# A change to a kernel

A Trainium2 kernel in Tile for eight cores. Each change is traced through the code before it is run; then its result is given, and at the end why.

## The inputs

From the reference program:

~~~python
D_MODEL = 2048
BATCH = 1
SEQ = 256
DEPTH = 2
CTX_LEN = 256
GRID_W = 64
EPS = 1e-6
SHORT_CONV = 3
A_DK = 128
A_DV = 128
A_HEADS = D_MODEL // 128
A_QK = A_HEADS * A_DK
A_WIDTH = A_HEADS * A_DV
DN_CHUNK = 64
B_WIDTH = D_MODEL
C_WIDTH = D_MODEL
C_GROUPS = D_MODEL // 128
C_CHUNK = 128
D_WIDTH = D_MODEL
D_GROUPS = 4
D_GW = D_WIDTH // D_GROUPS
POOL_RADII = (1, 2, 4, 8)
N_EVEN = (DEPTH + 1) // 2
N_ODD = DEPTH // 2
QKV_W = 2 * A_QK + A_WIDTH
EVEN_SPLITS = (QKV_W, QKV_W + A_WIDTH, QKV_W + A_WIDTH + 4 * A_HEADS,
               QKV_W + A_WIDTH + 4 * A_HEADS + B_WIDTH,
               QKV_W + A_WIDTH + 4 * A_HEADS + 2 * B_WIDTH,
               QKV_W + A_WIDTH + 4 * A_HEADS + 3 * B_WIDTH)
EVEN_COLS = QKV_W + A_WIDTH + 4 * A_HEADS + 4 * B_WIDTH
ODD_SPLITS = (2 * C_WIDTH, 3 * C_WIDTH, 3 * C_WIDTH + D_WIDTH)
ODD_COLS = 3 * C_WIDTH + 2 * D_WIDTH
kernel_name = 'hybrid_deltanet_shortconv_chunkmlp_pool_prefix_dit'
~~~

The reference program's inputs, by name, type and shape, before any split over the cores:

~~~text
x: bfloat16 [1, 256, 2048]
c: bfloat16 [1, 2048]
ctx: bfloat16 [1, 256, 2048]
c_ctx: bfloat16 [2048]
ada_w: bfloat16 [2, 2048, 6144]
ada_b: bfloat16 [2, 6144]
norm_w: bfloat16 [2, 2048]
e_w_in: bfloat16 [1, 2048, 16448]
e_conv_qkv: bfloat16 [1, 3, 6144]
e_a_log: bfloat16 [1, 2, 16]
e_dt_bias: bfloat16 [1, 2, 16]
e_head_norm: bfloat16 [1, 128]
e_conv_b: bfloat16 [1, 3, 2048]
e_w_out: bfloat16 [1, 4096, 2048]
o_w_in: bfloat16 [1, 2048, 10240]
o_ln_w: bfloat16 [1, 2048]
o_ln_b: bfloat16 [1, 2048]
o_w_s: bfloat16 [1, 16, 128, 128]
o_b_s: bfloat16 [1, 16, 128]
o_pool_w: bfloat16 [1, 4, 512, 512]
o_pool_scale: bfloat16 [1, 2048]
o_w_out: bfloat16 [1, 4096, 2048]
final_norm_w: bfloat16 [2048]
~~~

## The kernel

This version passes the check below. Parts that the changes do not touch are left out, as marked.

~~~python
import numpy as np
import ml_dtypes
import concourse.bass as bass
from concourse import mybir
BF = mybir.dt.bfloat16
F32 = mybir.dt.float32
ALU = mybir.AluOpType
ACT = mybir.ActivationFunctionType
AX = mybir.AxisListType
EPS = 1e-6
G8 = [list(range(8))]
RADII = (1, 2, 4, 8)
def dbg(*a):
    pass
def input_shard_spec():
    s = ("core_a", "core_b", "hbm")
    return {
        "e_w_out": (None, None, s),
        "o_w_out": (None, None, s),
        "norm_w": (None, s),
        "final_norm_w": (s,),
        "o_pool_scale": (None, s),
# ... lines 23 to 28 left out
def make_consts():
# ... lines 30 to 32 left out
    same = half[:, None] == half[None, :]
# ... lines 34 to 36 left out
    c["bones"] = same
    c["ident"] = np.eye(128)
    c["id64"] = (p[:, None] % 64) == np.arange(64)[None, :]
    c["hlo"] = np.broadcast_to((half == 0)[:, None], (128, 128))
# ... lines 41 to 49 left out
    for b in (1, 2, 4, 8, 16, 32):
        off = (j // (2 * b) == i // (2 * b)) & (j // b != i // b)
        c["lv%d" % b] = -2.0 * off
    c["ones"] = np.ones((128, 128))
    return c
def kernel(tc, ins, outs):
    nc = tc.nc
    V, A, P, T = nc.vector, nc.scalar, nc.gpsimd, nc.tensor
    import contextlib
    es = contextlib.ExitStack()
    with es:
        sb = es.enter_context(tc.tile_pool(name="sb", bufs=1))
        pp = es.enter_context(tc.tile_pool(name="pp", bufs=1, space=bass.MemoryType.PSUM))
        gd = contextlib.ExitStack()
        pre = contextlib.ExitStack()
        cur = [sb]
        def tl(shape, dt, name, tag=None, bufs=1, pool=None):
            return (pool or cur[0]).tile(shape, dt, name=name, tag=tag or name, bufs=bufs)
        SLOT = {"ada0_0": 0, "ada0_1": 1, "w_k": 3, "w_v": 4, "w_q": 5, "ada0_2": 6, "ada1_0": 7, "ada1_1": 0, "ada1_2": 1, "w_cg": 2,
                "w_hb": 6, "w_bg": 7, "w_zb": 0, "w_za": 1, "wo01": 3, "wo00": 4, "w_vo": 5, "w_po0": 2, "w_po1": 6, "w_zd": 7, "w_uo": 0,
                "w_zc": 1, "wo11": 3, "wo10": 4}
        def w8(name, ncol=256):
            return sb.tile([128, 16, ncol], BF, name=name, tag="W8_%d" % SLOT[name])
        def ps(tag="m", bufs=5, dt=F32):
            n = 512 if dt == F32 else 1024
            return pp.tile([128, n], dt, name="ps_" + tag, tag="ps_" + tag, bufs=bufs)
        def w(shape, dt, tag, bufs=2):
            return cur[0].tile(shape, dt, name=tag, tag=tag, bufs=bufs)
        lab = [""]
        pl = {}
        def rec(i_):
            pl.setdefault(lab[0], []).append(i_)
            return i_
        def mm(*a, **k):
            return rec(T.matmul(*a, **k))
        def tr(*a, **k):
            return rec(T.transpose(*a, **k))
        mh = tl([128, 1], F32, "mh")
        V.memset(mh[:], -0.5)
        def rpow(ap):
            return P.tensor_tensor(ap, ap, mh[0:ap.shape[0], :].to_broadcast(list(ap.shape)), ALU.pow)
        tw = tl([128, 1], F32, "tw")
# ... lines 92 to 95 left out
        def after(a, b, sync=True):
            cls = mybir.DependencyClass.Sync if sync else mybir.DependencyClass.NoSync
            tc.add_manual_dep(a.ins, b.ins.name, mybir.DependencyInfo(cls, mybir.DependencyReason.DATA), reason="load order")
        def bulk(out, in_):
            i_ = dma(out=out, in_=in_)
            if bulkq:
                after(i_, bulkq[-1], False)
            if len(bulkq) >= 3:
                after(i_, bulkq[-3])
            bulkq.append(i_)
            return i_
# ... lines 107 to 114 left out
        off, n = {}, 0
        for k_ in names:
            off[k_] = (n, cm[k_].shape[1])
            n += cm[k_].shape[1]
        nf = off["id64"][0] + 64
        carr = np.concatenate([np.asarray(cm[k_], np.float32) for k_ in names], axis=1).astype(ml_dtypes.bfloat16)
        cd = nc.inline_tensor(carr, name="consts_bf")
        cb = tl([128, n], BF, "cb")
        vrc = tl([64, 128], BF, "vrc")
        V.memset(vrc[:], 0.0)
        dma2(out=vrc[0:16, :], in_=ins["c"][0].rearrange("(t p) -> t p", p=128))
        dma2(out=vrc[16:32, :], in_=ins["c_ctx"].rearrange("(t p) -> t p", p=128))
        dma(out=cb[:, 0:nf], in_=cd[:, 0:nf])
        for t in (0, 1):
            for hf in (0, 1):
# ... lines 130 to 133 left out
        xo_ = sb.tile([64, 2048], BF, name="xown", tag="W8_2")
# ... lines 135 to 138 left out
        def load_x(i):
            src = ins["x"][0] if i < 2 else ins["ctx"][0]
            return dma(out=xs[i], in_=src[(i % 2) * 128:(i % 2) * 128 + 128, :])
        load_x(0)
        load_x(1)
        load_x(2)
        cf = tl([128, nf], F32, "cf")
        P.tensor_copy(cf[:], cb[:, 0:nf])
        def C(name):
            o, ww = off[name]
            return cb[:, o:o + ww]
        def CF(name):
            o, ww = off[name]
            return cf[:, o:o + ww]
# ... lines 153 to 177 left out
        W = {}
        def load_w(name, src, coff, ncol=256, pieces=2):
            t_ = w8("w_" + name) if ncol == 256 else tl([128, 16, ncol], BF, "w_" + name)
            for hf in range(pieces):
                kk = 16 // pieces
                bulk(out=t_[:, hf * kk:hf * kk + kk, :], in_=src[:, hf * kk:hf * kk + kk, coff])
            W[name] = t_
        def transpose_rows(src, name, pool=None):
            pt = ps("m", dt=BF)
            tr(pt[:, 0:64], src[:], C("ident")[0:64, 0:64])
            o = tl([128, 64], F32, name, pool=pool)
            V.tensor_copy(o[:], pt[:, 0:64])
            return o
        vc = transpose_rows(vrc, "vc")
        cur[0] = pre.enter_context(tc.tile_pool(name="pre", bufs=1))
        th = w([128, 32], F32, "c_th")
        A.activation(th[:], vc[:, 0:32], ACT.Tanh, scale=0.5)
        V.scalar_tensor_tensor(th[:], th[:], 1.0, vc[:, 0:32], ALU.add, ALU.mult)
        cT = tl([128, 2, 2, 16], BF, "cT", pool=sb)
        V.tensor_scalar(th[:], th[:], 0.5, None, ALU.mult)
        V.tensor_copy(cT[:, 0].rearrange("p a b -> p (a b)"), th[:])
        V.tensor_tensor(cT[:, 1].rearrange("p a b -> p (a b)"), th[:], cT[:, 0].rearrange("p a b -> p (a b)"), ALU.subtract)
        def mod_mm(out, wt, hh, ncol):
            for k in range(16):
                mm(out, lhsT=wt[:, k, hh * 128:hh * 128 + 128], rhs=cT[:, :, 0:ncol, k], start=(k == 0), stop=(k == 15))
        v0 = transpose_rows(vr0, "v0", sb)
        pay0 = tl([128, 2, 4], F32, "pay0", pool=sb)
        pm = ps("m")
        for t in (0, 1):
# ... lines 207 to 213 left out
        payi = V.scalar_tensor_tensor(pay0[:, :, 0:2], ms_[:, 2:4, 0:2], 1.0, v0[:, 44:46].unsqueeze(2).to_broadcast([128, 2, 2]), ALU.add, ALU.mult)
        mods = tl([128, 8, 8], F32, "mods", pool=sb)
        with tc.collective(replica_groups=G8, shared_outs=[mods[:]], sems=1) as cc:
            inc = cc.remote_dma_broadcast_einops(mods[:], pay0[:].rearrange("p a b -> p (a b)"), remote_sem=cc.sems[0], repeat="R p f -> S p R f")
# ... lines 218 to 220 left out
        after(dma(out=wab[:], in_=win[:, :, 8192:8256]), payi)
# ... lines 222 to 234 left out
        load_w("v", win, bass.ds(own + offs["v"], 256))
        hTa = tl([128, 16, 512], BF, "hT", pool=sb)
        hT = [hTa[:, k, :] for k in range(16)]
        ssq = tl([128, 5], F32, "ssq")
        rst = tl([128, 5], F32, "rst")
        junk = tl([128, 2048], BF, "junk")
        junk2 = tl([128, 2048], BF, "junk2")
        x32 = tl([64, 2048], F32, "x32")
        for i in (4, 0, 1, 2, 3):
            xi, np_ = (xo_[:], 64) if i == 4 else (xs[i], 128)
            if i in (0, 2):
                V.scalar_tensor_tensor(junk2[0:np_], xi, 1.0, xi, ALU.mult, ALU.mult, accum_out=ssq[0:np_, i:i + 1])
            else:
                A.activation(junk[0:np_], xi, ACT.Square, accum_out=ssq[0:np_, i:i + 1])
            rc_ = rst[0:np_, i:i + 1]
            p1_ = P.tensor_scalar(rc_, ssq[0:np_, i:i + 1], 1.0 / 2048, EPS, ALU.mult, ALU.add)
            if i != 4:
                after(p1_, p2_, False)
            p2_ = rpow(rc_)
            if i == 4:
                A.activation(x32[:], xi, ACT.Copy, scale=rc_)
            else:
                V.tensor_scalar(xi, xi, rc_, None, ALU.mult)
        onesf = tl([128, 128], F32, "onesf", pool=sb)
        V.memset(onesf[:], 1.0)
        md = mods[:].rearrange("p r (h c) -> p (r h) c", h=2)
        def h_cols(ks):
            for k in ks:
                pt = ps("m", dt=BF) if k % 3 else ps("acc", 2, BF)
                for i in range(4):
                    tr(pt[:, i * 128:i * 128 + 128], xs[i][:, k * 128:k * 128 + 128], C("ident"))
                for s_ in (0, 1):
                    o_ = hT[k][:, s_ * 256:s_ * 256 + 256]
                    if s_ == 0 or k % 8 == 3:
                        V.tensor_scalar(o_, pt[:, s_ * 256:s_ * 256 + 256], md[:, k, s_:s_ + 1], md[:, k, 2 + s_:3 + s_], ALU.mult, ALU.add)
                    else:
                        A.activation(o_, pt[:, s_ * 256:s_ * 256 + 256], ACT.Identity, scale=md[:, k, s_:s_ + 1], bias=md[:, k, 2 + s_:3 + s_])
        h32 = tl([128, 16, 64], F32, "h32")
        lab[0] = "x32"
        for q in (0, 1):
            pt = ps("m")
            for kk in range(8):
                tr(pt[:, kk * 64:kk * 64 + 64], x32[:, (q * 8 + kk) * 128:(q * 8 + kk) * 128 + 128], CF("ident")[0:64, 0:64])
            hv = h32[:, q * 8:q * 8 + 8, :].rearrange("p k (s t) -> p k s t", s=2)
            V.tensor_tensor(hv, pt[:].rearrange("p (k s t) -> p k s t", k=8, s=2), md[:, q * 8:q * 8 + 8, 0:2].unsqueeze(3).to_broadcast([128, 8, 2, 32]), ALU.mult)
            P.tensor_tensor(hv, hv, md[:, q * 8:q * 8 + 8, 2:4].unsqueeze(3).to_broadcast([128, 8, 2, 32]), ALU.add)
        wab32 = tl([128, 16, 64], F32, "wab32")
        P.tensor_copy(wab32[:], wab[:])
        pab = ps("m")
        for k in range(16):
            if k % 8 == 0:
                lab[0] = "hT%d" % (k // 8)
                h_cols(range(k // 8 * 3, k // 8 * 3 + 3))
                if k == 0:
                    lab[0] = "v1"
                    v1 = transpose_rows(vr1, "v1", sb)
                lab[0] = "pab%d" % (k // 8)
            mm(pab[0:64, 0:64], lhsT=wab32[:, k, :], rhs=h32[:, k, :], start=(k == 0), stop=(k == 15))
        pay_ab = tl([128, 64], F32, "pay_ab", pool=sb)
        V.memset(pay_ab[:], 0.0)
        abi = V.tensor_scalar(pay_ab[0:64, :], pab[0:64, 0:64], v1[0:64, 27:28], None, ALU.add)
        def gather(src, shape, dt, name, tag=None, bufs=1, pool=None):
            g = (pool or sb).tile([128, 8] + shape, dt, name=name, tag=tag or name, bufs=bufs)
            nd = "abc"[:len(shape)]
            pat = "R p %s -> S p R %s" % (" ".join(nd), " ".join(nd))
            with tc.collective(replica_groups=G8, shared_outs=[g[:]], sems=1) as cc:
                inc_ = cc.remote_dma_broadcast_einops(g[:], src, remote_sem=cc.sems[0], repeat=pat)
                cc.wait_inc(cc.sems[0], inc_, acquire=[g[:]])
            return g
        lab[0] = "pc"
        pc = ps("m")
        pcv = pc[:, 0:8].rearrange("p (n c) -> p n c", n=2)
        alog = tl([64, 64], F32, "alog", pool=sb)
        V.tensor_copy(alog[:], v1[0:64, 28:29].to_broadcast([64, 64]))
        for par in (0, 1):
            for d in (0, 1):
                hf = par if d == 0 else 1 - par
                mm(pcv[hf * 64:hf * 64 + 64, par, :], lhsT=alog[:], rhs=selt[:, d * 4:d * 4 + 4], start=True, stop=True)
        coef = tl([128, 2, 4], F32, "coef", pool=sb)
        A.activation(coef[:].rearrange("p a b -> p (a b)"), pc[:, 0:8], ACT.Exp)
        ncoef = tl([128, 2, 4], F32, "ncoef", pool=sb)
        V.tensor_scalar(ncoef[:], coef[:], -1.0, None, ALU.mult)
        kp = tl([8, 256], F32, "kp", pool=sb)
        V.memset(kp[:], 1.0)
        V.memset(kp[:, ::16], 0.0)
        kp4 = tl([8, 16], F32, "kp4", pool=sb)
        V.memset(kp4[:], 1.0)
        V.memset(kp4[:, ::4], 0.0)
        AB = gather(pay_ab[:], [64], F32, "AB")
        lab[0] = "hT2"
        h_cols(range(6, 16))
        lab[0] = ""
        dbg("hT", hTa[:])
        pre.close()
        cur[0] = gd.enter_context(tc.tile_pool(name="gd", bufs=1, reuse_waits="tile"))
        mms = []
        def inproj(wt, cols, ntok, tag="acc", bufs=2):
            p_ = ps(tag, bufs)
            m_ = cols.stop - cols.start
            for k in range(16):
                mms.append(mm(p_[0:m_, 0:ntok], lhsT=wt[:, k, cols], rhs=hT[k][:, 0:ntok], start=(k == 0), stop=(k == 15)))
            return p_
        def conv3(src, ntok, taps, tag, eng=V):
            acc = w([128, ntok], F32, tag)
            A.activation(acc[:], src[:, 0:ntok], ACT.Copy, scale=taps[1])
            segs = [(0, 4, 64)] + ([(256, 1, 256)] if ntok == 512 else [])
            for o_, r_, l_ in segs:
                sv = src[:, o_:o_ + r_ * l_].rearrange("p (r l) -> p r l", r=r_)
                av = acc[:, o_:o_ + r_ * l_].rearrange("p (r l) -> p r l", r=r_)
                eng.scalar_tensor_tensor(av[:, :, 1:], sv[:, :, :-1], taps[0], av[:, :, 1:], ALU.mult, ALU.add)
                eng.scalar_tensor_tensor(av[:, :, :-1], sv[:, :, 1:], taps[2], av[:, :, :-1], ALU.mult, ALU.add)
            return acc
        def conv3p(src, ntok, taps, tag):
            acc = tl([128, ntok], F32, tag, "vts")
            A.activation(acc[:], src[:, 0:ntok], ACT.Copy, scale=taps[1])
            sh_ = [tl([128, ntok], F32, "csh%d" % q, ("AT", "kts")[q]) for q in (0, 1)]
            for q in (0, 1):
                A.activation(sh_[q][:], src[:, 0:ntok], ACT.Copy, scale=taps[2 * q])
            for o_, r_, l_ in [(0, 4, 64)] + ([(256, 1, 256)] if ntok == 512 else []):
                av, s0, s1 = [t_[:, o_:o_ + r_ * l_].rearrange("p (r l) -> p r l", r=r_) for t_ in (acc, sh_[0], sh_[1])]
                P.tensor_tensor(av[:, :, 1:], s0[:, :, :-1], av[:, :, 1:], ALU.add)
                P.tensor_tensor(av[:, :, :-1], s1[:, :, 1:], av[:, :, :-1], ALU.add)
            return acc
        def silu2(out, src, ntok, tag):
            t_ = w([128, ntok], F32, tag, 1)
            A.activation(t_[:], src, ACT.Tanh, scale=0.5)
            V.scalar_tensor_tensor(out, t_[:], 1.0, src, ALU.add, ALU.mult)
        def project(nm, idx, h, ntok):
            p_ = inproj(W[nm], slice(h * 128, h * 128 + 128), ntok)
            taps = [v1[:, jt * 6 + idx * 2 + h:jt * 6 + idx * 2 + h + 1] for jt in range(3)]
            acc = conv3p(p_, ntok, taps, "caccp") if nm == "v" else conv3(p_, ntok, taps, "cacc%d" % ntok)
            s2 = tl([128, ntok], BF, "s2%s%d" % (nm, h))
            silu2(s2[:], acc[:], ntok, "cth%d" % ntok)
            return s2
        def inv_norm(srcs, ntok, scale, name):
            nt = ntok // 128
            pq = ps("m")
            for h in (0, 1):
                sq = w([128, ntok], BF, "sq%d" % ntok, 1)
                A.activation(sq[:], srcs[h][:], ACT.Square)
                for t in range(nt):
                    mm(pq[:, t * 2 + h:t * 2 + h + 1], lhsT=sq[:, t * 128:t * 128 + 128], rhs=C("ones")[:, 0:1], start=True, stop=True)
            rn = tl([128, nt, 2], F32, name)
            rf = rn[:].rearrange("p a b -> p (a b)")
            V.tensor_scalar(rf, pq[:, 0:nt * 2], scale, 4 * EPS * scale, ALU.mult, ALU.add)
            rpow(rf)
            return rn
        BASE = (256, 0)
        def chunk(n, d):
            s, m = n // 4, n % 4
            c_ = m if d == 0 else 3 - m
            return BASE[s] + 64 * c_, c_, c_ % 2
        HS = (slice(0, 64), slice(64, 128))
        MSEL = (slice(0, 4, 3), slice(1, 3))
        ab = tl([64, 2, 8, 32], F32, "ab", "dg", 2)
        for s in (0, 1):
            A.copy(ab[:, s], AB[0:64, :, s * 32:s * 32 + 32])
        ab = ab[:].rearrange("p s r t -> p (s r t)")
        ada02 = w8("ada0_2")
        after(bulk(out=ada02[:], in_=ada_v[0][:, :, bass.ds(own + 4096, 256)]), abi)
        after(dma(out=cb[:, nf:], in_=cd[:, nf:]), abi)
        def load_wo(src, name):
            v_ = src.rearrange("(k p) c -> p k c", p=128)
            t_ = [None, None]
            for hf in (1, 0):
                t_[hf] = w8("%s%d" % (name, hf))
                for q in (0, 1):
                    bulk(out=t_[hf][:, q * 8:q * 8 + 8, :], in_=v_[:, hf * 16 + q * 8:hf * 16 + q * 8 + 8, :])
            return t_
        ada1 = []
        for t in range(3):
            ada1.append(w8("ada1_%d" % t))
            bulk(out=ada1[t][:], in_=ada_v[1][:, :, bass.ds(own + 2048 * t, 256)])
        for nm in ("q", "cg", "hb", "bg", "zb", "za"):
            load_w(nm, win, bass.ds(own + offs[nm], 256))
        wo0 = load_wo(ins["e_w_out"][0], "wo0")
        xo = tl([128, 2, 256], BF, "xo", pool=sb)
        dma(out=xo[:], in_=ins["x"][0].rearrange("(t p) c -> p t c", p=128)[:, :, bass.ds(own, 256)])
        owin = ins["o_w_in"][0].rearrange("(k p) c -> p k c", p=128)
        dma(out=bmt[:], in_=bmd[bass.ds(pid, 1), :, :].rearrange("a p c -> (a p) c"))
        dma(out=rct[:], in_=rcd[bass.ds(pid, 1), :].to_broadcast([128, 256]))
        load_w("vo", owin, bass.ds(own + 2048, 256))
        pg0 = pid - pid % 2
        load_w("po0", owin, bass.ds(pg0 * 256 + 6144, 256))
        load_w("po1", owin, bass.ds(pg0 * 256 + 6400, 256))
        load_w("zd", owin, bass.ds(own + 8192, 256))
        load_w("uo", owin, bass.ds(own, 256))
        load_w("zc", owin, bass.ds(own + 4096, 256))
        pw_ = tl([128, 4, 256], BF, "pw_", pool=sb)
        pwflat = ins["o_pool_w"][0].rearrange("g (k p) c -> p g k c", p=128)
        dma(out=pw_[:], in_=pwflat[:, bass.ds(pid // 2, 1), :, bass.ds((pid % 2) * 256, 256)].rearrange("p g k c -> p (g k) c"))
        ws = tl([128, 2, 128], BF, "ws", pool=sb)
        dma(out=ws[:], in_=ins["o_w_s"][0].rearrange("g p q -> p g q"))
        bs = tl([1, 256], BF, "bs", pool=sb)
        dma(out=bs[:], in_=ins["o_b_s"][0:1].rearrange("a g q -> a (g q)"))
        lnb = tl([1, 256], BF, "lnb", pool=sb)
        dma(out=lnb[:], in_=ins["o_ln_b"][0:1])
        fnw = tl([128, 256], BF, "fnw", pool=sb)
        dma(out=fnw[:], in_=ins["final_norm_w"].rearrange("(a c) -> a c", a=1).to_broadcast([128, 256]))
        lab[0] = "py"
        py = ps("m")
        pyv = py[:, 0:32].rearrange("p (n c) -> p n c", n=8)
        for n_ in range(8):
            for d in (0, 1):
                t0, _, hf = chunk(n_, d)
                lastsel = mm(pyv[hf * 64:hf * 64 + 64, n_, :], lhsT=ab[:, t0:t0 + 64], rhs=selt[:, d * 4:d * 4 + 4], start=True, stop=True)
        yv = tl([128, 32], F32, "yv")
        V.tensor_copy(yv[:], py[:, 0:32])
        ny = tl([128, 32], F32, "ny")
        V.scalar_tensor_tensor(ny[:], yv[:], -1.0, yv[:], ALU.mult, ALU.min)
# ... lines 445 to 467 left out
        dbg("yv", yv[:])
        lab[0] = "pgt"
        pgt = ps("m")
        for par in (0, 1):
            mm(pgt[0:8, par * 128:par * 128 + 128], lhsT=gbc[:, par].rearrange("p a b -> p (a b)"), rhs=CF("ident"), start=True, stop=True)
        pgs = pgt[0:8, 0:256].rearrange("p (a b) -> p a b", a=4)
        X = tl([8, 4, 64], F32, "scanx")
        V.tensor_copy(X[:, 0::3, :], pgs[:, 0::3, :])
        V.tensor_copy(X[:, 1:3, :], pgs[:, 1:3, ::-1])
        Xf = X[:].rearrange("p a b -> p (a b)")
        V.tensor_tensor_scan(Xf, kp[:], Xf, 0.0, ALU.mult, ALU.add)
        Xb = X[:].rearrange("p a (b c) -> p (a b) c", c=16)
        bo = tl([8, 16], F32, "scanb")
        V.tensor_copy(bo[:], Xb[:, :, 15])
        V.tensor_tensor_scan(bo[:], kp4[:], bo[:], 0.0, ALU.mult, ALU.add)
        V.tensor_tensor(X[:, :, 16:].rearrange("p a (b c) -> p a b c", c=16), X[:, :, 16:].rearrange("p a (b c) -> p a b c", c=16),
                        bo[:].rearrange("p (a b) -> p a b", a=4)[:, :, 0:3].unsqueeze(3).to_broadcast([8, 4, 3, 16]), ALU.add)
# ... lines 485 to 488 left out
        V.tensor_tensor(Xo[:, 1], tot.to_broadcast([8, 4, 64]), Xo[:, 0], ALU.subtract)
        lab[0] = "pg0"
        pg = ps("m")
        pgv = pg[:, 0:64].rearrange("p (q n h) -> p q n h", q=4, n=8)
        for par in (0, 1):
            for qi in (0, 1):
                if qi == 0:
                    mm(pgv[:, qi, par::2, :], lhsT=Xo[:, qi, 2 * par:2 * par + 2, :].rearrange("p a b -> p (a b)"), rhs=CF("ident")[0:8, 0:8], start=True, stop=True)
        gg = tl([128, 4, 8, 2], F32, "gg")
        V.tensor_copy(gg[:, 0].rearrange("p n h -> p (n h)"), pg[:, 0:16])
        def cols8(ap):
            return ap.rearrange("p n h -> p (n h)").unsqueeze(2).to_broadcast([128, 8, 64])
        def diag(ap, dt, name, tag, eng=V):
            o = tl([128, 8, 64], dt, name, tag, 2)
            eng.tensor_tensor(o[:], CF("id64").unsqueeze(1).to_broadcast([128, 8, 64]), cols8(ap), ALU.mult)
            return o
        def v8(ap):
            return ap[:].rearrange("p (a b) -> p a b", a=8)
        Es = []
        for st_ in (0, 1):
            n0 = st_ * 4
            gcs = gg[:, 0, n0:n0 + 4, :]
            dg = diag(gcs, F32, "dg%d" % st_, "dg", P if st_ else V)
            lab[0] = "pe%d" % st_
            pe = ps("m")
            mm(pe[:].rearrange("p (a b) -> p a b", a=2), lhsT=C("ident"), rhs=C("mneg").unsqueeze(1).to_broadcast([128, 2, 256]), start=True, stop=False)
            mm(pe[:], lhsT=CF("bones"), rhs=dg[:].rearrange("p a b -> p (a b)"), start=False, stop=True)
            df = w([128, 8, 64], F32, "df", 1)
            V.tensor_tensor(df[:], v8(pe), cols8(gcs), ALU.subtract)
            e_ = tl([128, 8, 64], BF, "E%d" % st_)
            A.activation(e_[:], df[:], ACT.Exp)
            Es.append(e_)
        lab[0] = "k"
        kT = [project("k", 1, h, 512) for h in (0, 1)]
        lab[0] = "rk"
        rkn = inv_norm(kT, 512, 1.0, "rkn")
        rkp = tl([128, 8, 2], F32, "rkp")
        for hf in (0, 1):
            for q in (0, 1):
                tlx = q if hf == 0 else 1 - q
                V.tensor_copy(rkp[HS[hf]].rearrange("p (s m) h -> p s m h", s=2)[:, :, MSEL[q], :],
                              rkn[HS[hf]].rearrange("p (s t) h -> p s t h", s=2)[:, ::-1, tlx, :].unsqueeze(2).to_broadcast([64, 2, 2, 2]))
        sc_ = tl([128, 4, 8, 2], F32, "sc_")
        A.activation(sc_[:, 2], gb[:, :, 2:4], ACT.Exp)
        V.tensor_scalar(sc_[:, 2], sc_[:, 2], 0.5, None, ALU.mult)
        V.tensor_tensor(sc_[:, 3], sc_[:, 2], rkp[:], ALU.mult)
        GB = []
        for st_ in (0, 1):
            n0 = st_ * 4
            lab[0] = "pG%d" % st_
            pG = ps("m")
            pGv = pG[:].rearrange("p (m h i) -> p m h i", m=4, h=2)
            for m in range(4):
                for h in (0, 1):
                    for d in (0, 1):
                        t0, _, hf = chunk(n0 + m, d)
                        mm(pGv[HS[hf], m, h, :], lhsT=kT[h][:, t0:t0 + 64], rhs=kT[h][:, t0:t0 + 64], start=True, stop=True)
            N = tl([128, 8, 64], BF, "N%d" % st_)
            V.tensor_tensor(N[:], v8(pG), cols8(rkp[:, n0:n0 + 4, :]), ALU.mult)
            GB.append(N)
        for st_ in (0, 1):
            N = GB[st_]
            dgb = diag(sc_[:, 3, st_ * 4:st_ * 4 + 4, :], BF, "dgb%d" % st_, "dgb")
            lab[0] = "pB%d" % st_
            pB = ps("m")
            mm(pB[:], lhsT=C("bones"), rhs=dgb[:].rearrange("p a b -> p (a b)"), start=True, stop=True)
            V.tensor_tensor(N[:], v8(pB), N[:], ALU.mult)
        Ns = []
        for st_ in (0, 1):
            V.tensor_tensor(GB[st_][:], GB[st_][:], Es[st_][:], ALU.mult)
            Ns.append(GB[st_])
        P.tensor_tensor(Es[1][:], Es[1][:], cols8(rkp[:, 4:8, :]), ALU.mult)
        lab[0] = "pgr"
        pg = ps("m")
        pgv = pg[:, 0:64].rearrange("p (q n h) -> p q n h", q=4, n=8)
        for par in (0, 1):
            for qi in (0, 1):
                if qi:
                    mm(pgv[:, qi, par::2, :], lhsT=Xo[:, qi, 2 * par:2 * par + 2, :].rearrange("p a b -> p (a b)"), rhs=CF("ident")[0:8, 0:8], start=True, stop=True)
                mm(pgv[:, 2 + qi, par::2, :], lhsT=X[:, 2 * par + qi, 63:64].to_broadcast([8, 128]), rhs=CF("ident")[0:8, 0:8], start=True, stop=True)
        V.tensor_copy(gg[:, 1:4].rearrange("p q n h -> p (q n h)"), pg[:, 16:64])
        dbg("gg", gg[:])
        lab[0] = "init"
        NL = [{}, {}]
        RT = [None, None]
        idb = C("id64").unsqueeze(1).to_broadcast([128, 8, 64])
        LV = (1, 2, 4, 8, 16, 32)
        for b in LV:
            for s in (0, 1):
                NL[s][b] = tl([128, 8, 64], BF, "NL%d_%d" % (b, s))
                (V if b <= 2 else P).tensor_tensor(NL[s][b][:], Ns[s][:], C("lv%d" % b).unsqueeze(1).to_broadcast([128, 8, 64]), ALU.mult)
        for s in (0, 1):
            rt = w([128, 8, 2, 64], BF, "RT%d" % s)
            V.tensor_tensor(rt[:, :, 0, :], NL[s][1][:], idb, ALU.add)
            pU = ps("m")
            for pr in range(8):
                for hs in HS:
                    mm(pU[hs, pr * 64:pr * 64 + 64], lhsT=NL[s][1][hs, pr, :], rhs=C("id64")[hs, :], start=True, stop=True)
            V.tensor_tensor(rt[:, :, 1, :], v8(pU), idb, ALU.add)
            RT[s] = rt
        sb0 = tl([128, 8, 2], F32, "sb0")
        V.tensor_tensor(sb0[:], gg[:, 0], gb[:, :, 2:4], ALU.add)
        A.activation(sc_[:, 0], sb0[:], ACT.Exp)
        A.activation(sc_[:, 1], gg[:, 1], ACT.Exp)
        V.tensor_tensor(sc_[:, 0:2], sc_[:, 0:2], rkp[:].unsqueeze(1).to_broadcast([128, 2, 8, 2]), ALU.mult)
        egc = tl([128, 4, 2], F32, "egc")
        A.activation(egc[:], gg[:, 0, 4:8], ACT.Exp)
        egh = tl([128, 2, 8, 2], F32, "egh")
        A.activation(egh[:], gg[:, 2:4], ACT.Exp)
        egl = tl([128, 8, 2, 2], F32, "egl")
        for d in (0, 1):
            V.tensor_copy(egl[:, 0::2, d, :], egh[:, d, 0::2, :])
            V.tensor_copy(egl[:, 1::2, d, :], egh[:, 1 - d, 1::2, :])
        lab[0] = "v"
        vT = [project("v", 2, h, 512) for h in (0, 1)]
        lab[0] = ""
        k_, v_ = pl["k"], pl["v"]
        seq = []
        for g_ in ("x32", "hT0", "v1", "pab0", "hT1", "pab1", "pc", "hT2", k_[:3], "py", k_[3:16], "pgt", k_[16:25], "pg0", k_[25:], "pe0", "pe1", v_[:16],
                   "rk", "pG0", "pG1", v_[16:24], "pB0", "pB1", "pgr", v_[24:]):
            seq += pl[g_] if isinstance(g_, str) else g_
        for a_, b_ in zip(seq, seq[1:]):
            after(b_, a_, False)
        pm = ps("m")
        MW = [ada02] + ada1
        for t in range(4):
            for hh in (0, 1):
                mod_mm(pm[:, (t * 2 + hh) * 2:(t * 2 + hh) * 2 + 2], MW[t], hh, 1)
        mc = tl([128, 8, 2], F32, "mc", pool=sb)
        V.tensor_copy(mc[:].rearrange("p a b -> p (a b)"), pm[:, 0:16])
        mcol = tl([128, 8], F32, "mcol", pool=sb)
        V.tensor_tensor(mcol[:], mc[:, :, 0], mc[:, :, 1], ALU.add)
        V.tensor_tensor(mcol[:], mcol[:], v0[:, 36:44], ALU.add)
        V.scalar_tensor_tensor(mcol[:, 4:6], mcol[:, 4:6], 1.0, v0[:, 46:48], ALU.add, ALU.mult)
        gt0, sh1, a1, gt1 = [[mcol[:, t * 2 + hh:t * 2 + hh + 1] for hh in (0, 1)] for t in range(4)]
        kts = tl([128, 8, 128], BF, "kts")
        vts = tl([128, 8, 128], BF, "vts")
        for src, dst in ((kT, kts), (vT, vts)):
            pt = ps("m", dt=BF)
            for t in range(4):
                for h in (0, 1):
                    tr(pt[:, t * 256 + h * 128:t * 256 + h * 128 + 128], src[h][:, t * 128:t * 128 + 128], C("ident"))
            A.copy(dst[:].rearrange("p a b -> p (a b)"), pt[:])
        qT = [project("q", 0, h, 256) for h in (0, 1)]
        rqn = inv_norm(qT, 256, 128.0, "rqn")
        rqp = tl([128, 4, 2], F32, "rqp")
        for hf in (0, 1):
            for q in (0, 1):
                tlx = q if hf == 0 else 1 - q
                V.tensor_copy(rqp[HS[hf], MSEL[q], :], rqn[HS[hf], tlx, :].unsqueeze(1).to_broadcast([64, 2, 2]))
        Ru, Rw = [None, None], [None, None]
        Us = {}
        chain = []
        def pe_chain(first, last):
            if chain:
                after(first, chain[-1], False)
            chain.append(last)
        def stage_u(s, b):
            rt = RT[s]
            pU = ps("m")
            ii = []
            for pr in range(8):
                for hs in HS:
                    ii.append(mm(pU[hs, pr * 64:pr * 64 + 64], lhsT=NL[s][b][hs, pr, :], rhs=rt[hs, pr, 1, :], start=True, stop=True))
            pe_chain(ii[0], ii[-1])
            U = w([128, 8, 64], BF, "U%d" % s, 1)
            A.copy(U[:].rearrange("p a b -> p (a b)"), pU[:])
            Us[s] = U
        def stage_r(s, b):
# ... lines 658 to 660 left out
            if b == 32:
                pR = ps("m")
                ii.append(mm(v8(pR), lhsT=C("ident"), rhs=rt[:, :, 0, :], start=True, stop=True))
                for pr in range(8):
                    for hs in HS:
# ... lines 666 to 668 left out
                Rw[s] = tl([128, 8, 64], BF, "Rw%d" % s)
                V.tensor_tensor(Ru[s][:], v8(pR), cols8(sc_[:, 2, n0:n0 + 4, :]), ALU.mult)
                V.tensor_tensor(Rw[s][:], v8(pR), cols8(sc_[:, 0, n0:n0 + 4, :]), ALU.mult)
                return
            rn = w([128, 8, 2, 64], BF, "RT%d" % s)
            for q in (1, 0):
                pR = ps("m")
                if q:
                    ii.append(mm(pR[:], lhsT=C("ident"), rhs=rt[:, q * 4:q * 4 + 4].rearrange("p a b c -> p (a b c)"), start=True, stop=True))
                kw = dict(start=False, stop=True, skip_group_check=True) if q else dict(start=True, stop=True)
                for pi in range(4):
                    pr = q * 4 + pi
                    for hs in HS:
                        ii.append(mm(pR[hs, pi * 128:pi * 128 + 64], lhsT=U[hs, pr, :], rhs=rt[hs, pr, 0, :], **kw))
                        ii.append(mm(pR[hs, pi * 128 + 64:pi * 128 + 128], lhsT=rt[hs, pr, 0, :], rhs=U[hs, pr, :], **kw))
                dst = rn[:, q * 4:q * 4 + 4].rearrange("p a b c -> p (a b c)")
                if q:
                    A.copy(dst, pR[:])
                else:
                    V.tensor_tensor(dst, pR[:], rt[:, 0:4].rearrange("p a b c -> p (a b c)"), ALU.add)
            pe_chain(ii[0], ii[-1])
            RT[s] = rn
        prev = None
        for b in LV[1:]:
# ... lines 693 to 701 left out
        for m in range(4):
            for h in (0, 1):
                for d in (0, 1):
                    t0, _, hf = chunk(4 + m, d)
                    mm(pQv[HS[hf], m, h, :], lhsT=kT[h][:, t0:t0 + 64], rhs=qT[h][:, t0:t0 + 64], start=True, stop=True)
        dgq = diag(rqp[:], BF, "dgq", "dgb")
        V.tensor_tensor(Es[1][:], v8(pQ), Es[1][:], ALU.mult)
        pB = ps("m")
        mm(pB[:], lhsT=C("bones"), rhs=dgq[:].rearrange("p a b -> p (a b)"), start=True, stop=True)
        AT = tl([128, 4, 2, 2, 64], BF, "AT")
# ... lines 712 to 717 left out
        V.tensor_tensor(egc[:], egc[:], rqp[:], ALU.mult)
        dge = diag(egc[:], BF, "dge", "dgb")
        qg = []
        for hf, cn in ((0, "hlo"), (1, "hhi")):
# ... lines 722 to 725 left out
            for q in (0, 1):
                c_ = (0, 2)[q] if hf == 0 else (3, 1)[q]
                for h in (0, 1):
                    V.tensor_tensor(o[:, MSEL[q], h, :], pv[:, MSEL[q], h, :], qT[h][:, c_ * 64:c_ * 64 + 64].unsqueeze(1).to_broadcast([128, 2, 64]), ALU.mult)
            qg.append(o)
        wTn = []
        for hf in (0, 1):
            pw = ps("m")
            for m in range(4):
                d = 0 if m % 2 == hf else 1
                t0, c_, _ = chunk(4 + m, d)
                for h in (0, 1):
# ... lines 738 to 743 left out
        po = ps("o", 1)
        mm(po[:], lhsT=C("ident"), rhs=zer[:].to_broadcast([128, 512]), start=True, stop=True)
        pov = po[:].rearrange("p (h c i) -> p h c i", h=2, c=4)
        kw = dict(start=False, stop=True, skip_group_check=True)
        def x_step(m):
            n_ = 4 + m
            Sx = S[n_ - 1]
            p1 = ps("m")
            for d in (0, 1):
                t0, c_, hf = chunk(n_, d)
                ti = c_ // 2
                for h in (0, 1):
# ... lines 756 to 759 left out
            for h in (0, 1):
                for d in (0, 1):
                    t0, c_, hf = chunk(n_, d)
                    mm(pov[:, h, c_, :], lhsT=Sx[d][:, h, :], rhs=qg[hf][:, m, h, :], **kw)
                mm(pov[:, h, (MSEL[0] if m in (0, 3) else MSEL[1]), :], lhsT=vn[:, h, :], rhs=AT[:, m, h], **kw)
        PT, Qm = [], []
        for n_ in range(7):
            s, m = n_ // 4, n_ % 4
            pu = ps("m")
            puv = pu[:].rearrange("p (h a c) -> p h a c", h=2, a=2)
            for d in (0, 1):
                t0, c_, hf = chunk(n_, d)
                ti = (1 - s) * 2 + c_ // 2
                for h in (0, 1):
                    mm(puv[HS[hf], h, 0, :], lhsT=Ru[s][HS[hf], m * 2 + h, :], rhs=vts[HS[hf], ti * 2 + h, :], start=True, stop=True)
                    if n_:
                        mm(puv[HS[hf], h, 1, :], lhsT=Rw[s][HS[hf], m * 2 + h, :], rhs=kts[HS[hf], ti * 2 + h, :], start=True, stop=True)
            na = 2 if n_ else 1
            uw = w([128, 2, 2, 128], BF, "uw", 3)
            for h in (0, 1):
                A.mul(uw[:, h, 0:na, :], puv[:, h, 0:na, :], sc_[:, 1, n_, h:h + 1])
            qn, pn = [None, None], [None, None]
            for d in (0, 1):
                t0, c_, hf = chunk(n_, d)
                ti = (1 - s) * 2 + c_ // 2
                pq = ps("m")
                pqv = pq[:].rearrange("p (h a c) -> p h a c", h=2, a=2)
                for h in (0, 1):
                    mm(pqv[:, h, 0, :], lhsT=kts[HS[hf], ti * 2 + h, :], rhs=uw[HS[hf], h, 0, :], start=True, stop=True)
                    if n_:
                        mm(pqv[:, h, 1, :], lhsT=uw[HS[hf], h, 1, :], rhs=kts[HS[hf], ti * 2 + h, :], start=True, stop=True)
                qn[d] = tl([128, 2, 128], BF, "Q%d_%d" % (n_, d), "Q%d" % d, 5)
                (A.copy if d else V.tensor_copy)(qn[d][:], pqv[:, :, 0, :])
                if n_:
                    pn[d] = tl([128, 2, 128], BF, "P%d_%d" % (n_, d), "P%d" % d, 4)
                    P.tensor_tensor(pn[d][:], C("ident").unsqueeze(1).to_broadcast([128, 2, 128]), egl[:, n_, d, :].unsqueeze(2).to_broadcast([128, 2, 128]), ALU.mult)
                    V.tensor_tensor(pn[d][:], pn[d][:], pqv[:, :, 1, :], ALU.subtract)
            PT.append(pn)
            Qm.append(qn)
        S = [list(Qm[0])]
        for n_ in range(1, 7):
            sn = []
            for d in (0, 1):
                p_ = ps("m")
                for h in (0, 1):
                    mm(p_[:, h * 128:h * 128 + 128], lhsT=PT[n_][d][:, h, :], rhs=S[-1][d][:, h, :], start=True, stop=True)
                o = tl([128, 2, 128], BF, "S%d_%d" % (n_, d), "S%d" % d, 5)
                V.tensor_tensor(o[:].rearrange("p h c -> p (h c)"), p_[:, 0:256], Qm[n_][d][:].rearrange("p h c -> p (h c)"), ALU.add)
                sn.append(o)
            S.append(sn)
            if n_ >= 3:
                x_step(n_ - 3)
        yb = tl([128, 2, 256], BF, "yb")
        za2 = []
        for h in (0, 1):
            cols = slice(h * 128, h * 128 + 128)
            pc_ = inproj(W["cg"], cols, 256)
            cs = w([128, 256], F32, "cs", 1)
            A.copy(cs[:], pc_[:, 0:256])
            ph = inproj(W["hb"], cols, 256)
            ch = w([128, 256], F32, "ch", 1)
            V.tensor_tensor(ch[:], ph[:, 0:256], cs[:], ALU.mult)
            taps = [v1[:, 18 + 2 * jt + h:19 + 2 * jt + h] for jt in range(3)]
            acc = conv3(ch, 256, taps, "cacc256")
            pb = inproj(W["bg"], cols, 256)
# ... lines 825 to 829 left out
        for h in (0, 1):
            pz = inproj(W["za"], slice(h * 128, h * 128 + 128), 256)
            z2 = tl([128, 256], F32, "za2%d" % h)
            silu2(z2[:], pz[:, 0:256], 256, "cth256")
            V.tensor_scalar(z2[:], z2[:], 0.5, v1[:, 24:25], ALU.mult, ALU.mult)
            za2.append(z2)
        dbg("yb", yb[:])
        YB = gather(yb[:].rearrange("p a b -> p (a b)"), [512], BF, "YB", "G8", 2)
        sqo = w([128, 512], BF, "sq512", 1)
        A.activation(sqo[:], po[:], ACT.Square)
        pq = ps("m")
        for q in range(4):
            mm(pq[:, q:q + 1], lhsT=sqo[:, q * 128:q * 128 + 128], rhs=C("ones")[:, 0:1], start=True, stop=True)
        ro = tl([128, 4], F32, "ro")
        V.tensor_scalar(ro[:], pq[:, 0:4], 1.0 / 128, EPS, ALU.mult, ALU.add)
        rpow(ro[:])
        dro = tl([128, 4, 128], BF, "dro", "dgb", 2)
        for q in range(4):
            V.tensor_scalar(dro[:, q, :], C("ident"), ro[:, q:q + 1], None, ALU.mult)
# ... lines 849 to 856 left out
        YO = gather(yo[:], [512], BF, "YO", "G8", 2)
        gd.close()
        cur[0] = es.enter_context(tc.tile_pool(name="l1", bufs=1, reuse_waits="tile"))
# ... lines 860 to 869 left out
        HB = []
        def split(dst, src):
            V.tensor_copy(dst[:, :, 0], src)
            V.tensor_tensor(dst[:, :, 1], src, dst[:, :, 0], ALU.subtract)
# ... lines 874 to 897 left out
            V.tensor_scalar(dr[:, t, :], CF("ident"), r1[:, t:t + 1], None, ALU.mult)
# ... lines 899 to 902 left out
        KO = list(range(0, 16, 2)) + list(range(1, 16, 2))
        def hb(k, sl):
            return HB[k % 2][:, k // 2, sl]
        def tform(wt, h, name):
            p_ = ps("acc", 2)
            for i, k in enumerate(KO):
                mm(p_[:, 0:257], lhsT=wt[:, k, h * 128:h * 128 + 128], rhs=hb(k, slice(0, 257)), start=(i == 0), stop=(i == 15))
            o = w([128, 257], F32, name)
            V.tensor_tensor(o[:, 0:256], p_[:, 0:256], rrep[:], ALU.mult)
            V.tensor_copy(o[:, 256:257], p_[:, 256:257])
            return o
# ... lines 914 to 926 left out
        ST = gather(st[:], [4], F32, "ST")
# ... lines 928 to 937 left out
        def silu2b(o):
            hb_ = w([128, 1], F32, "hb_")
            V.tensor_scalar(hb_[:], o[:, 256:257], 0.5, None, ALU.mult)
            t_ = w([128, 256], F32, "cth256", 1)
            A.activation(t_[:], o[:, 0:256], ACT.Tanh, scale=0.5, bias=hb_[:])
            V.tensor_scalar(o[:, 0:256], o[:, 0:256], o[:, 256:257], None, ALU.add)
            V.scalar_tensor_tensor(o[:, 0:256], t_[:], 1.0, o[:, 0:256], ALU.add, ALU.mult)
            return o[:, 0:256]
# ... lines 946 to 962 left out
        YD = gather(yd[:], [512], BF, "YD", "G8", 2)
# ... lines 964 to 1009 left out
        YC = gather(yc[:], [512], BF, "YC", "G8", 2)
# ... lines 1011 to 1018 left out
            V.tensor_scalar(dg1[:, e, :], CF("ident"), gt1[e], None, ALU.mult)
# ... lines 1020 to 1039 left out
        FB = gather(pay2[:], [520], BF, "FB", "GH", 1, cur[0])
# ... lines 1041 to 1049 left out
~~~

## The check

Each version is built for the chip and then run in the instruction-level simulator with its race detector on. The run must end, and the outputs must be finite and agree with the reference within bounds. A version can fail by a data race, a semaphore race, a deadlock, NaN or inf, wrong values, a read of memory that it has not written, or a refusal by the build. The simulator fills memory that was never written with NaN and refuses most reads of bytes that still belong to an earlier tile. Tile gives a tile its slot at its first write; tiles of one tag take their slots in the order in which the code first writes them, while other ready work may be reordered; a deadlock over slots is found when the kernel is built.

## Change 1, to the kernel above

~~~diff
--- before.py
+++ after.py
@@ -269,6 +269,14 @@
                         V.tensor_scalar(o_, pt[:, s_ * 256:s_ * 256 + 256], md[:, k, s_:s_ + 1], md[:, k, 2 + s_:3 + s_], ALU.mult, ALU.add)
                     else:
                         A.activation(o_, pt[:, s_ * 256:s_ * 256 + 256], ACT.Identity, scale=md[:, k, s_:s_ + 1], bias=md[:, k, 2 + s_:3 + s_])
+        pwm = ps("o", 1)
+        def warm(label, n_):
+            l_, lab[0] = lab[0], label
+            for _ in range(n_):
+                mm(pwm[:, 0:nf], lhsT=C("ident"), rhs=cb[:, 0:nf], start=True, stop=True)
+            lab[0] = l_
+        warm("w0", 20)
+        warm("w1", 8)
         h32 = tl([128, 16, 64], F32, "h32")
         lab[0] = "x32"
         for q in (0, 1):
@@ -369,15 +377,15 @@
         def inv_norm(srcs, ntok, scale, name):
             nt = ntok // 128
             pq = ps("m")
+            rn = tl([128, 2, nt], F32, name)
             for h in (0, 1):
                 sq = w([128, ntok], BF, "sq%d" % ntok, 1)
                 A.activation(sq[:], srcs[h][:], ACT.Square)
                 for t in range(nt):
-                    mm(pq[:, t * 2 + h:t * 2 + h + 1], lhsT=sq[:, t * 128:t * 128 + 128], rhs=C("ones")[:, 0:1], start=True, stop=True)
-            rn = tl([128, nt, 2], F32, name)
-            rf = rn[:].rearrange("p a b -> p (a b)")
-            V.tensor_scalar(rf, pq[:, 0:nt * 2], scale, 4 * EPS * scale, ALU.mult, ALU.add)
-            rpow(rf)
+                    mm(pq[:, h * nt + t:h * nt + t + 1], lhsT=sq[:, t * 128:t * 128 + 128], rhs=C("ones")[:, 0:1], start=True, stop=True)
+                V.tensor_scalar(rn[:, h, :], pq[:, h * nt:h * nt + nt], scale, 4 * EPS * scale, ALU.mult, ALU.add)
+                rpow(rn[:, h, :])
+            rn = rn[:].rearrange("p h t -> p t h")
             return rn
         BASE = (256, 0)
         def chunk(n, d):
@@ -388,7 +396,7 @@
         MSEL = (slice(0, 4, 3), slice(1, 3))
         ab = tl([64, 2, 8, 32], F32, "ab", "dg", 2)
         for s in (0, 1):
-            A.copy(ab[:, s], AB[0:64, :, s * 32:s * 32 + 32])
+            P.tensor_copy(ab[:, s], AB[0:64, :, s * 32:s * 32 + 32])
         ab = ab[:].rearrange("p s r t -> p (s r t)")
         ada02 = w8("ada0_2")
         after(bulk(out=ada02[:], in_=ada_v[0][:, :, bass.ds(own + 4096, 256)]), abi)
@@ -548,7 +556,7 @@
             GB.append(N)
         for st_ in (0, 1):
             N = GB[st_]
-            dgb = diag(sc_[:, 3, st_ * 4:st_ * 4 + 4, :], BF, "dgb%d" % st_, "dgb")
+            dgb = diag(sc_[:, 3, st_ * 4:st_ * 4 + 4, :], BF, "dgb%d" % st_, "dgb", P if st_ else V)
             lab[0] = "pB%d" % st_
             pB = ps("m")
             mm(pB[:], lhsT=C("bones"), rhs=dgb[:].rearrange("p a b -> p (a b)"), start=True, stop=True)
@@ -604,7 +612,7 @@
         lab[0] = ""
         k_, v_ = pl["k"], pl["v"]
         seq = []
-        for g_ in ("x32", "hT0", "v1", "pab0", "hT1", "pab1", "pc", "hT2", k_[:3], "py", k_[3:16], "pgt", k_[16:25], "pg0", k_[25:], "pe0", "pe1", v_[:16],
+        for g_ in ("w0", "x32", "w1", "hT0", "v1", "pab0", "hT1", "pab1", "hT2", "pc", k_[:3], "py", k_[3:16], "pgt", k_[16:25], "pg0", k_[25:], "pe0", "pe1", v_[:16],
                    "rk", "pG0", "pG1", v_[16:24], "pB0", "pB1", "pgr", v_[24:]):
             seq += pl[g_] if isinstance(g_, str) else g_
         for a_, b_ in zip(seq, seq[1:]):
~~~

### Trace

1. The diff, in order.
 - New `pwm = ps("o", 1)` and `warm`: 20 matmuls labelled `w0` and 8 labelled `w1`, writing PSUM tag `ps_o` from `cb[:, 0:nf]`.
 - `inv_norm`: `rn` becomes `[128, 2, nt]`, the `pq` columns become `h * nt + t`, scaling and `rpow` run per head, and a rearranged view is returned.
 - `ab` copy: from `A.copy` to `P.tensor_copy`, SBUF to SBUF.
 - `dgb1`: the multiply moves from V to P, tag `dgb`.
 - The `seq` tuple: `w0` goes before `x32`, `w1` after it, and `"pc", "hT2"` becomes `"hT2", "pc"`.

2. `pwm`. Does it fit in PSUM, and does it block `po`? The tags are `ps_m` with 5 banks, `ps_acc` with 2 and `ps_o` with 1, which is 8 banks in all. The Trainium skill gives 8 banks per partition, so the new tile takes no new bank. `po = ps("o", 1)` is first written much later in code, and `pwm` has no accessor after its 28 matmuls, so its slot is released by then. Each matmul has `start=True, stop=True`, on one engine, and nobody reads the result. `lhsT` is `[128,128]` bf16 and `rhs` is the `cb[:, 0:nf]` that `dma(out=cb[:, 0:nf], in_=cd[:, 0:nf])` writes earlier. The width `nf` must not exceed 512; the list `names` lies in lines 107 to 114, which are left out, so its value cannot be formed here.

3. Labels in `warm`. `lab[0]` is saved, set, and restored, so `pl["w0"]` holds 20 instructions and `pl["w1"]` 8, both non-empty before `seq` is formed. In code all 28 precede `x32`; in `seq` the order is w0, x32, w1. The tag `ps_o` holds one tile here and w0 writes it first, so placing w1 behind x32 conflicts with no slot order.

4. `inv_norm`, with `ntok=512`, `nt=4`. Head 0 writes columns 0..3 and head 1 writes 4..7; V reads 0:4 and then 4:8. Every column read was written. Could V's read of columns 0:4 meet PE's writes of 4..7 in the same bank? Both accesses are on the one tile `pq`, so Tile serialises them by bank. The second head's `start=True` clears bits and leaves the data, as the Trainium skill says of `first_mm`, so columns 0..3 would survive it anyway.
 For `ntok=256`, `nt=2`: columns 0..1 and 2..3, the same pattern.
 `rn[:, h, :]` is `[128, nt]`; in `rpow`, `mh[0:128, :]` broadcasts to that shape, and P touches SBUF only.

5. Consumers of the returned view. It is p t h with t at step 1 and h at step `nt`. `rkn[HS[hf]].rearrange("p (s t) h -> p s t h", s=2)` splits t=4 into 2 by 2, which a uniform step permits. Then `[:, ::-1, tlx, :]` gives `[64, 2, 2]` and the broadcast gives `[64, 2, 2, 2]`, as before. `rqn[HS[hf], tlx, :]` gives `[64, 2]`. Index t,h reads element h*nt+t, which is what was written for tile t and head h. The values are kept.

6. `ab` and `dgb1`. `P.tensor_copy` reads SBUF `AB[0:64, ...]` written by the gather and writes SBUF `ab`; both are f32, with no PSUM operand. `diag(..., P)` reads `cf` and `sc_` and writes `dgb1`, all in SBUF, the same form as the existing `dg1` on P. Cross-engine waits come from Tile.

7. The `seq` swap. The edges come from `for a_, b_ in zip(seq, seq[1:]): after(b_, a_, False)`, so each PE instruction listed is ordered after the one before it. Now every `hT2` transpose must come before the first `pc` matmul.
 Which tiles do these write? `pc = ps("m")`, whose four matmuls under `lab[0] = "pc"` stand in the code before `lab[0] = "hT2"` and `h_cols(range(6, 16))`. No hunk moves that code.
 In `h_cols`, `pt = ps("m", dt=BF) if k % 3 else ps("acc", 2, BF)`:
 k=6: acc. k=7, 8: m. k=9: acc. k=10, 11: m. k=12: acc. k=13, 14: m. k=15: acc.
 So six `ps_m` tiles of `hT2` (k=7, 8, 10, 11, 13, 14) follow `pc` in code order of that tag.

8. Does that order bind when slots are free? Tiles of one tag are first written in the order in which the code writes them. So the k=7 tile, in tag `ps_m`, may get its slot only after `pc` has got its own, that is, after the first `pc` matmul is issued. That matmul is held by the chain until the k=15 transposes, which are held by those of k=7. The schedule goes: k=6's four transposes on acc can go; k=7's first transpose waits for `pc` to be placed; `pc`'s first matmul waits for k=15. The loop is closed, and five banks do not open it, because it lies in the order and not in the count.

9. Might some line close this? Check the rest of `seq` against code order for tag m: x32's two tiles; hT0 (k=1, 2); v1; pab, first written in pab0 after v1; hT1 (k=4, 5); then in the old tuple pc, hT2, py, pgt, pg0, pe0, pe1, rk, pG0, pG1, pB0, pB1, pgr. In the old tuple the m-tiles come in code order throughout; the entries taken out of order (`k_[...]`, `v_[...]`) write only tag acc, where k precedes v as in code. So the old list never contradicts a tag's order. The new list does at exactly one pair, pc and hT2. NoSync edges still bind the order of issue: both instructions are on PE, and the edge places one after the other on its queue.

10. Other consequences of the swap: `coef` reads `pc` later, which would only delay it. `alog` and `selt` do not depend on hT2. No second path frees the cycle.

11. Weighing. Steps 2 to 6 leave no certain fault; `nf` is the one unseen width. Step 8 is a cycle on every schedule: the manual edges put `hT2` before `pc`, and the tag `ps_m` puts `pc` before k=7 of `hT2`. It would be met while the build schedules the kernel, before any simulation. The forecast is a deadlock found by the build.

Verdict before the run: it deadlocks (chance of passing: 6 in 100).

### Result

The version deadlocked.

~~~text
concourse.bass_interp.DeadlockException: Deadlock detected!
Tile YB_2304 (needed by I-2305, InstRemoteDMABroadcastHostgenTriggerAnt from kernel.py::308) is waiting for a slot of tag 'G8' of pool 'sb' (bufs=2); all of that tag's slots are held by xs0_126, xs1_127.
Tile w_hb_513 (needed by I-514, InstDMACopy from kernel.py::100) is waiting for a slot of tag 'W8_6' of pool 'sb' (bufs=1); all of that tag's slots are held by ada0_2_498.
If the tiles on a line above must be live at the same time, raise bufs= for their tag or give some of them another tag.
Core 0, ins I-402, InstMatmult from kernel.py::84 deadlocked waiting for instruction I-488, InstMatmult from kernel.py::86 to start in instruction I-402
Core 0, ins I-403, InstMatmult from kernel.py::84 deadlocked waiting for instruction I-402, InstMatmult from kernel.py::84 to start in instruction I-403
Core 0, ins I-404, InstMatmult from kernel.py::84 deadlocked waiting for instruction I-403, InstMatmult from kernel.py::84 to start in instruction I-404
Core 0, ins I-407, InstActivation from kernel.py::322 deadlocked waiting for instruction I-403, InstMatmult from kernel.py::84 to complete in instruction I-407
Core 0, ins I-407, InstActivation from kernel.py::322 deadlocked waiting for instruction I-405, InstMatmult from kernel.py::84 to complete in instruction I-407
Core 0, ins I-407, InstActivation from kernel.py::322 deadlocked waiting for instruction I-402, InstMatmult from kernels/tile_own_ee
~~~

## Trying a fix

Step 8 holds: I-402 is the first `pc` matmul (line 84), waiting for I-488, the last `hT2` transpose (line 86); I-407 is the `coef` Exp. YB and w_hb only queue behind. The message is cut. For `pc` and `hT2`, code order is to follow `seq`.

~~~diff
--- before.py
+++ after.py
@@ -310,17 +310,6 @@
                 cc.wait_inc(cc.sems[0], inc_, acquire=[g[:]])
             return g
-        lab[0] = "pc"
-        pc = ps("m")
-        pcv = pc[:, 0:8].rearrange("p (n c) -> p n c", n=2)
         alog = tl([64, 64], F32, "alog", pool=sb)
         V.tensor_copy(alog[:], v1[0:64, 28:29].to_broadcast([64, 64]))
-        for par in (0, 1):
-            for d in (0, 1):
-                hf = par if d == 0 else 1 - par
-                mm(pcv[hf * 64:hf * 64 + 64, par, :], lhsT=alog[:], rhs=selt[:, d * 4:d * 4 + 4], start=True, stop=True)
-        coef = tl([128, 2, 4], F32, "coef", pool=sb)
-        A.activation(coef[:].rearrange("p a b -> p (a b)"), pc[:, 0:8], ACT.Exp)
-        ncoef = tl([128, 2, 4], F32, "ncoef", pool=sb)
-        V.tensor_scalar(ncoef[:], coef[:], -1.0, None, ALU.mult)
         kp = tl([8, 256], F32, "kp", pool=sb)
         V.memset(kp[:], 1.0)
@@ -332,4 +321,15 @@
         lab[0] = "hT2"
         h_cols(range(6, 16))
+        lab[0] = "pc"
+        pc = ps("m")
+        pcv = pc[:, 0:8].rearrange("p (n c) -> p n c", n=2)
+        for par in (0, 1):
+            for d in (0, 1):
+                hf = par if d == 0 else 1 - par
+                mm(pcv[hf * 64:hf * 64 + 64, par, :], lhsT=alog[:], rhs=selt[:, d * 4:d * 4 + 4], start=True, stop=True)
+        coef = tl([128, 2, 4], F32, "coef", pool=sb)
+        A.activation(coef[:].rearrange("p a b -> p (a b)"), pc[:, 0:8], ACT.Exp)
+        ncoef = tl([128, 2, 4], F32, "ncoef", pool=sb)
+        V.tensor_scalar(ncoef[:], coef[:], -1.0, None, ALU.mult)
         lab[0] = ""
         dbg("hT", hTa[:])
~~~

The `ps_m` tiles of `hT2` are now written in code before `pc`, as `seq` demands, and `pc` still precedes `py`, so the loop is gone. No tile, bank or byte is added, and `coef` and `ncoef` are likely read only later. The remaining risk is a fault the deadlock hid: the unseen width `nf` in the `pwm` matmuls, or the new per-head `inv_norm`. Both look sound, so a pass is the likelier outcome. Chance of passing: 87 in 100.

The patched version passed the check.

The pass confirms that writing the `pc` tile after the tiles of `hT2` removes the loop, and it covers `pwm` and the per-head `inv_norm` as well; the patched version was not run on a chip. The patch cures the fault for the check, keeps every line of the change and adds no edge. That `coef` and `ncoef` are read only later was a guess at left-out lines. No other printed pair in `seq` needs mending.

## Why change 1 failed

The deciding rule is stated with the check: tiles of one tag are first written in the order in which the code writes them. The edges from `seq` bind the same PE instructions, so the two orders must agree whether or not a bank is free. Before the change the tuple had `"pc", "hT2"`, as the code did, and that agreement protected these lines.

On a chip. The build stops while the instructions are being ordered, so no program exists and nothing reaches a chip.

The trace in hindsight. The forecast was right, with the real cause. Steps 7 and 8 decided it. The recount holds: 5 for `ps_m` plus 2 plus 1 gives 8 banks; in `hT2`, k = 6, 9, 12, 15 use acc and six tiles use m; the `inv_norm` columns are 0..3 and 4..7, then 0..1 and 2..3.

Step 2 left `nf` open because `names` is not printed; the patched version passes with the same `warm` code, so that width is accepted, as are the new `inv_norm`, `ab` and `dgb1` lines. Step 8's claim that five banks do not open the loop agrees with the message, whose printed part lists no `ps_m` slot shortage.

To carry over. When a hand-written order list for one engine is permuted, compare it, tag by tag, with the order in which the code first writes tiles of that tag; a contradiction is a cycle even when slots are free.
